# A change to a kernel

A Trainium2 kernel in Tile. Each change is traced through the code before it is run; then its result is given, and at the end why.

## The reference

~~~python
import numpy as np
def setup_inputs():
    m, k, n = 4096, 4096, 4096
    return {
        "a": np.random.randn(m, k).astype(np.float32),
        "b": np.random.randn(k, n).astype(np.float32),
    }
def reference(a: np.ndarray, b: np.ndarray) -> np.ndarray:
    x = np.matmul(a, b)
    return 0.5 * x * (1 + np.tanh(np.sqrt(2 / np.pi) * (x + 0.044715 * x**3)))
import ml_dtypes as _ml_dtypes
import numpy as _np
_setup_inputs, _reference = setup_inputs, reference
def setup_inputs():
    def given(v):
        return v.astype(_np.float32) if getattr(v, "dtype", None) == _np.float64 else v
    return {name: given(v) for name, v in _setup_inputs().items()}
def reference(**inputs):
    out = _reference(**inputs)
    one = not isinstance(out, (tuple, list))
    got = [_np.asarray(v).astype(t) for v, t in zip([out] if one else out, ['float32'])]
    return got[0] if one else tuple(got)
import numpy as _np_drawn
_drawn = setup_inputs
def setup_inputs():
    _np_drawn.random.seed(234168313)
    return _drawn()
~~~

## The kernel

This version passes the check below.

~~~python
from contextlib import ExitStack
import concourse.bass as bass
import concourse.tile as tile
from concourse import mybir
from concourse._compat import with_exitstack
F32 = mybir.dt.float32
F16 = mybir.dt.float16
BF16 = mybir.dt.bfloat16
U32 = mybir.dt.uint32
I32 = mybir.dt.int32
ACT = mybir.ActivationFunctionType
ALU = mybir.AluOpType
AX = mybir.AxisListType
P = 128
Q = 32
NC = 512
KC = 1024
NJ = KC // P
RUN = KC // 4
RT = 4
TM = RT * P
AHEAD = 2
PRODUCTS = [
    ("Y", "11", ("12", "22", 1)),
    ("X", ("11", "12", -1), "22"),
    ("X", ("12", "22", -1), ("21", "22", 1)),
    ("X", ("11", "22", -1), ("11", "22", -1)),
    ("X", "22", ("21", "11", 1)),
    ("Y", ("22", "21", -1), "11"),
    ("Y", ("21", "11", -1), ("11", "12", 1)),
]
NP = len(PRODUCTS)
QPH = 4
SQUARE_MAX = 2.0**26
A_LOW, A_RATIO = 2.0**-8, 16.0
B_LOW, B_RATIO = 2.0**-13, 64.0
TOTAL_MAX = 2.0**60
def general_path(tc, a, b, out):
    nc = tc.nc
    M, K = a.shape
    _, N = b.shape
    NCHK = K // KC
    a_v = a.rearrange("(x mm) (c g r) -> c g mm x r", mm=Q, g=4, r=RUN)
    b_v = b.rearrange("(c p j) n -> c p j n", p=P, j=NJ)
    with ExitStack() as ctx:
        pool = ctx.enter_context(tc.tile_pool(name="gen", bufs=2))
        psum_pool = ctx.enter_context(tc.tile_pool(name="gps", bufs=2, space=bass.MemoryType.PSUM))
        with tc.For_i(0, N, NC) as n0:
            bc = pool.tile([P, NCHK, NJ, NC], BF16, name="gB", tag="gB")
            for c in range(NCHK):
                nc.gpsimd.dma_start(out=bc[:, c, :, :], in_=b_v[c, :, :, bass.ds(n0, NC)])
            for t in range(M // P):
                at = pool.tile([P, NCHK, NJ, P], BF16, name="gA", tag="gA")
                for c in range(NCHK):
                    s = pool.tile([P, 4, RUN], BF16, name="gS", tag="gS")
                    for g in range(4):
                        nc.gpsimd.dma_start(
                            out=s[g * Q : (g + 1) * Q, :, :], in_=a_v[c, g, :, 4 * t : 4 * t + 4, :]
                        )
                    nc.vector.transpose(
                        at[:, c, :, :].rearrange("p j (mb q) -> p j mb q", q=Q),
                        s.rearrange("p mb (q j) -> p j mb q", j=NJ),
                    )
                acc = psum_pool.tile([P, NC], F32, name="gacc", tag="gacc")
                for c in range(NCHK):
                    for j in range(NJ):
                        nc.tensor.matmul(
                            acc[:, :], at[:, c, j, :], bc[:, c, j, :],
                            start=(c == 0 and j == 0), stop=(c == NCHK - 1 and j == NJ - 1),
                        )
                y = pool.tile([P, NC], F32, name="gy", tag="gy")
                nc.scalar.activation(y[:, :], acc[:, :], ACT.Gelu_apprx_tanh)
                nc.sync.dma_start(out=out[t * P : (t + 1) * P, bass.ds(n0, NC)], in_=y[:, :])
@with_exitstack
def half_path(
    ctx: ExitStack,
    tc: tile.TileContext,
    a: bass.AP,
    b: bass.AP,
    out: bass.AP,
):
    nc = tc.nc
    M, K = a.shape
    _, N = b.shape
    MH, KH, NH = M // 2, K // 2, N // 2
    NMB = MH // TM
    NNB = NH // NC
    CH = KH // KC
    pool = ctx.enter_context(tc.tile_pool(name="sb", bufs=1))
    psum_pool = ctx.enter_context(tc.tile_pool(name="psum", bufs=1, space=bass.MemoryType.PSUM))
    dram_pool = ctx.enter_context(tc.tile_pool(name="dram", bufs=1, space=bass.MemoryType.DRAM))
    n_seg = M * K // (P * RUN)
    stat_a = pool.tile([P, n_seg], F32, name="stat_a", tag="stat_a")
    stat_b = pool.tile([P, 3, 2 * NNB], F32, name="stat_b", tag="stat_b")
    segments = iter(range(n_seg))
    checks = iter(range(2 * NNB))
    a_v = a.rearrange("(x mm) (c g r) -> c g mm x r", mm=Q, g=4, r=RUN)
    b_v = b.rearrange("(c p j) n -> c p j n", p=P, j=NJ)
    a_tiles, b_tiles = {}, {}
    a_slot = {"11": 0, "12": 1, "22": 2, "21": 3}
    b_slot = {"12": 0, "22": 1, "21": 2, "11": 3}
    staged = {}
    def load_a(mb, quad, c):
        ih, kh = int(quad[0]) - 1, int(quad[1]) - 1
        x0 = (ih * MH + mb * TM) // Q
        s = pool.tile([P, TM // Q, RUN], F16, name="stage", tag="stage", bufs=2)
        for g in range(4):
            nc.gpsimd.dma_start(
                out=s[g * Q : (g + 1) * Q, :, :],
                in_=a_v[kh * CH + c, g, :, x0 : x0 + TM // Q, :],
            )
        staged[mb, quad, c] = s
    def turn_a(mb, quad, c):
        s = staged.pop((mb, quad, c))
        t = pool.tile([P, NJ // 2, TM * 2], F16, name="aT", tag=f"aT{a_slot[quad]}{c}")
        src = s.bitcast(U32).rearrange("p mb (q jj) -> p jj mb q", q=Q)
        dst = t.bitcast(U32).rearrange("p jj (mb q) -> p jj mb q", q=Q)
        nc.vector.transpose(dst, src)
        a_tiles[mb, quad, c] = t
        for x in range(TM // Q):
            k = next(segments)
            junk = pool.tile([P, RUN], BF16, name="junk", tag="junk")
            nc.scalar.activation(
                junk[:, :], s[:, x, :], ACT.Square, accum_out=stat_a[:, k : k + 1]
            )
    def load_b(nb, quad, c):
        kh, jh = int(quad[0]) - 1, int(quad[1]) - 1
        n0 = jh * NH + nb * NC
        t = pool.tile([P, NJ, NC], F16, name="bR", tag=f"bR{b_slot[quad]}{c}")
        nc.gpsimd.dma_start(out=t[:, :, :], in_=b_v[kh * CH + c, :, :, n0 : n0 + NC])
        b_tiles[nb, quad, c] = t
    def part(tiles, blk, quad, q):
        t = tiles[blk, quad, q // 2].rearrange("p x y -> p (x y)")
        w = 4 * NC
        return t[:, (q % 2) * w : (q % 2 + 1) * w]
    energy, squares = {}, {}
    W = 2 * NC
    def square_b(nb, quad, c, h):
        src = b_tiles[nb, quad, c].rearrange("p x y -> p (x y)")[:, h * W : (h + 1) * W]
        half = quad[1]
        if half not in energy:
            t = energy[half] = pool.tile([P, W], BF16, name="energy", tag=f"energy{half}")
        else:
            t = pool.tile([P, W], BF16, name="square", tag="square", bufs=2)
            squares.setdefault(half, []).append(t)
        nc.scalar.activation(t[:, :], src, ACT.Square)
    def add_squares():
        for half in squares:
            for t in squares[half]:
                tt(energy[half], energy[half], t, ALU.add)
        squares.clear()
    def weigh_b():
        for half in sorted(energy):
            k, t = next(checks), energy[half]
            nc.vector.tensor_tensor(out=t[:, :NC], in0=t[:, :NC], in1=t[:, NC:], op=ALU.add)
            for r, op in enumerate((ALU.max, ALU.min, ALU.add)):
                nc.vector.tensor_reduce(
                    out=stat_b[:, r, k : k + 1], in_=t[:, :NC], axis=AX.X, op=op
                )
        energy.clear()
    def gather():
        s = pool.tile([P, 6], F32, name="seen", tag="seen")
        for r, op in enumerate((ALU.max, ALU.min, ALU.add)):
            nc.vector.tensor_reduce(out=s[:, r : r + 1], in_=stat_a[:, :], axis=AX.X, op=op)
            nc.vector.tensor_reduce(out=s[:, 3 + r : 4 + r], in_=stat_b[:, r, :], axis=AX.X, op=op)
        d = dram_pool.tile([P, 6], F32, name="seen_d", tag="seen_d")
        nc.sync.dma_start(out=d[:, :], in_=s[:, :])
        return d
    def verdict(d):
        row = {}
        for f in (0, 3):
            row[f] = pool.tile([P, W], BF16, name="row", tag=f"energy{1 + f // 3}").bitcast(F32)
            row[f] = row[f][0:1, : 3 * P].rearrange("o (p f) -> o p f", f=3)
            nc.sync.dma_start(
                out=row[f], in_=d.rearrange("(o p) f -> o p f", o=1)[:, :, f : f + 3]
            )
        v = pool.tile([1, 6], F32, name="v", tag="v")
        for r, op in enumerate((ALU.max, ALU.min, ALU.add)):
            for f in (r, 3 + r):
                nc.vector.tensor_reduce(
                    out=v[:, f : f + 1], in_=row[f - r][:, :, r], axis=AX.X, op=op
                )
        ok = pool.tile([1, 9], F32, name="ok", tag="ok")
        k = 0
        for f, low, ratio in ((0, A_LOW, A_RATIO), (3, B_LOW, B_RATIO)):
            for src, bound, op in (
                (f, SQUARE_MAX, ALU.is_le), (f + 1, low, ALU.is_ge), (f + 2, TOTAL_MAX, ALU.is_le)
            ):
                nc.vector.tensor_scalar(
                    out=ok[:, k : k + 1], in0=v[:, src : src + 1], scalar1=bound, scalar2=None, op0=op
                )
                k += 1
            nc.vector.tensor_scalar(
                out=v[:, f + 1 : f + 2], in0=v[:, f + 1 : f + 2], scalar1=ratio, scalar2=None, op0=ALU.mult
            )
            nc.vector.tensor_tensor(
                out=ok[:, k : k + 1], in0=v[:, f : f + 1], in1=v[:, f + 1 : f + 2], op=ALU.is_le
            )
            k += 1
        nc.vector.tensor_reduce(out=ok[:, 8:9], in_=ok[:, 0:8], axis=AX.X, op=ALU.min)
        flag = pool.tile([1, 1], I32, name="flag", tag="flag")
        nc.vector.tensor_copy(out=flag[:, :], in_=ok[:, 8:9])
        return flag
    sums = {}
    def make_sums(mb, nb, s, q):
        _, oa, ob = PRODUCTS[s]
        got = []
        for tiles, blk, o, tag in ((a_tiles, mb, oa, "aS"), (b_tiles, nb, ob, "bS")):
            if isinstance(o, str):
                got.append(part(tiles, blk, o, q))
                continue
            t = pool.tile([P, 4 * NC], F16, name=tag, tag=tag, bufs=AHEAD + 1)
            nc.vector.tensor_tensor(
                out=t[:, :], in0=part(tiles, blk, o[0], q), in1=part(tiles, blk, o[1], q),
                op=ALU.add if o[2] > 0 else ALU.subtract,
            )
            got.append(t)
        sums[mb, nb, s, q] = got
    groups = []
    order = list(range(NNB))
    for mb in range(NMB):
        groups += [(mb, nb) for nb in order]
        order = order[-1:] + order[:-1]
    banks = {}
    post = {}
    def multiply(gi, s, q):
        mb, nb = groups[gi]
        chain = PRODUCTS[s][0]
        first = q == 0 and (s == 0 or s == 1)
        sa, sb = sums.pop((mb, nb, s, q))
        sa = sa.rearrange("p (jj m e) -> p jj m e", jj=2, e=2)
        sb = sb.rearrange("p (kt n) -> p kt n", n=NC)
        for i in range(RT):
            if first:
                par = (gi + (chain == "Y")) % 2
                banks[chain, i] = psum_pool.tile([P, NC], F32, name=f"acc{chain}", tag=f"bank{par}{i}")
            for j in range(4):
                nc.tensor.matmul(
                    banks[chain, i][:, :],
                    sa[:, j // 2, i * P : (i + 1) * P, j % 2],
                    sb[:, j, :],
                    start=first and j == 0,
                    stop=q == QPH - 1 and j == 3,
                    skip_group_check=True,
                )
            if q == QPH - 1:
                settle(gi, s, i)
    def keep(tag, src, bufs):
        t = pool.tile([P, NC], F32, name=tag, tag=tag, bufs=bufs)
        nc.scalar.copy(out=t[:, :], in_=src[:, :])
        return t
    def emit(gi, i, ih, jh, y, src):
        mb, nb = groups[gi]
        nc.scalar.activation(y[:, :], src[:, :], ACT.Gelu_apprx_tanh)
        r0 = ih * MH + mb * TM + i * P
        c0 = jh * NH + nb * NC
        nc.sync.dma_start(out=out[r0 : r0 + P, c0 : c0 + NC], in_=y[:, :])
    def new_y():
        return pool.tile([P, NC], F32, name="y", tag="y", bufs=4)
    def tt(o, x, y, op):
        nc.vector.tensor_tensor(out=o[:, :], in0=x[:, :], in1=y[:, :], op=op)
    def settle(gi, s, i):
        X, Y = banks.get(("X", i)), banks.get(("Y", i))
        if s == 1:
            m5 = keep("m5", X, 2)
            y = new_y()
            tt(y, Y, m5, ALU.subtract)
            emit(gi, i, 0, 1, y, y)
        elif s == 2:
            post["x7", i] = keep("x7", X, RT)
        elif s == 3:
            x1 = post["x1", i] = keep("x1", X, RT)
            x7 = post["x7", i]
            tt(x7, x1, x7, ALU.subtract)
            tt(x1, Y, x1, ALU.subtract)
        elif s == 4:
            y = new_y()
            emit(gi, i, 0, 0, y, X)
            x1 = post["x1", i]
            tt(x1, X, x1, ALU.add)
        elif s == 5:
            y = new_y()
            tt(y, post.pop(("x1", i)), Y, ALU.subtract)
            emit(gi, i, 1, 0, y, y)
        elif s == 6:
            y = new_y()
            tt(y, Y, post.pop(("x7", i)), ALU.add)
            emit(gi, i, 1, 1, y, y)
    before = {}
    def at(gi, s, q, fn, *args):
        before.setdefault((gi * NP + s) * QPH + q, []).append((fn, args))
    def load_and_turn(gi, quad, c):
        load_a(0, quad, c)
        turn_a(0, quad, c)
    first = -AHEAD * QPH
    T0 = -3
    for c in range(CH):
        at(0, 0, T0 + 2 * c, load_a, 0, "11", c)
        at(0, 0, T0 + 2 * c, load_b, 0, "12", c)
        at(0, 0, T0 + 2 * c, load_b, 0, "22", c)
        at(0, 0, T0 + 2 * c, turn_a, 0, "11", c)
    for c in range(CH):
        at(0, 0, c, load_a, 0, "12", c)
        at(0, 0, 1 + 2 * c, turn_a, 0, "12", c)
    for c in range(CH):
        at(0, 0, 2 + c, load_a, 0, "22", c)
        at(0, 0, 2 + c, load_b, 0, "21", c)
        at(0, 1, 1 + 2 * c, turn_a, 0, "22", c)
    for c in range(CH):
        at(0, 1, c, load_b, 0, "11", c)
    for c in range(CH):
        at(0, 1, 2 + c, load_a, 0, "21", c)
        at(0, 2, 1 + 2 * c, turn_a, 0, "21", c)
    nxt_b = {"12": "22", "22": "21", "21": "12", "11": "11"}
    nxt_a = {"11": "12", "12": "22", "22": "11", "21": "21"}
    def move_slots(slots, nxt):
        old = dict(slots)
        for quad in slots:
            slots[quad] = old[nxt[quad]]
    for gi in range(len(groups) - 1):
        (mb, nb), (mb1, nb1) = groups[gi], groups[gi + 1]
        na, nbb = mb1 != mb, nb1 != nb
        if na:
            at(gi, 3, 0, move_slots, a_slot, nxt_a)
        if nbb:
            at(gi, 3, 0, move_slots, b_slot, nxt_b)
        for c in range(CH):
            if nbb:
                at(gi, 3, 2 * c + 1, load_b, nb1, "12", c)
                at(gi, 4, 2 * c + 1, load_b, nb1, "22", c)
                at(gi, 6, 2 * c + 1, load_b, nb1, "21", c)
            if na:
                at(gi, 4, c, load_a, mb1, "11", c)
                at(gi, 5, 2 * c, turn_a, mb1, "11", c)
                at(gi, 5, 2 * c + 1, load_a, mb1, "12", c)
                at(gi, 6, 2 * c, turn_a, mb1, "12", c)
                at(gi, 6, 2 * c + 1, load_a, mb1, "22", c)
                at(gi + 1, 0, 2 * c + 1, turn_a, mb1, "22", c)
                at(gi + 1, 1, c, load_a, mb1, "21", c)
                at(gi + 1, 3 + c, 0, turn_a, mb1, "21", c)
            if nbb:
                at(gi, 6, 2 * c + 1, load_b, nb1, "11", c)
    for mb in range(NMB):
        gi = mb * NNB + 1
        nb = groups[gi][1]
        pieces = [(quad, c, h) for quad in ("22", "12", "21", "11") for c in range(CH) for h in range(NJ // 2)]
        for x, piece in enumerate(pieces):
            n = x // 2 if x < 16 else x - 8
            at(gi, n // QPH, n % QPH, square_b, nb, *piece)
            at(gi, (n + 1) // QPH, (n + 1) % QPH, add_squares)
        at(gi, 6, 2, weigh_b)
    said = {}
    def ask():
        said["seen"] = gather()
    def answer():
        said["flag"] = verdict(said["seen"])
    def read():
        said["value"] = nc.values_load(
            said["flag"][0:1, 0:1], min_val=0, max_val=1,
            skip_runtime_bounds_check_because="a comparison's result",
        )
    at(len(groups) - 2, 0, 0, ask)
    at(len(groups) - 2, 3, 0, answer)
    at(len(groups) - 1, 0, 0, read)
    with tc.manual_schedule():
        steps = [(gi, s, q) for gi in range(len(groups)) for s in range(NP) for q in range(QPH)]
        for n in range(T0, len(steps)):
            for fn, args in before.get(n, ()):
                fn(*args)
            if 0 <= n + AHEAD < len(steps):
                gi, s, q = steps[n + AHEAD]
                make_sums(*groups[gi], s, q)
            if n >= 0:
                multiply(*steps[n])
    return said["value"]
def kernel_body(tc: tile.TileContext, a: bass.AP, b: bass.AP, out: bass.AP):
    stands = half_path(tc, a, b, out)
    with tc.If(stands == 0):
        general_path(tc, a, b, out)
_INS = ['a', 'b']
_OUTS = [((4096, 4096), 'float32')]
def kernel(**inputs):
    import numpy as _np
    import concourse.bacc as _bacc
    import concourse.tile as _tile
    from concourse import mybir as _mybir
    from concourse.bass_utils import run_bass_kernel_spmd as _run
    nc = _bacc.Bacc("TRN2", target_bir_lowering=False, num_devices=1)
    arrays, args = {}, []
    for name in _INS:
        a = _np.ascontiguousarray(inputs[name])
        if a.dtype.kind in "iu":
            a = a.astype(_np.int64)
        arrays[f"in_{name}_dram"] = a
        args.append(nc.dram_tensor(f"in_{name}_dram", a.shape, _mybir.dt.from_np(a.dtype), kind="ExternalInput").ap())
    for i, (shape, dtype) in enumerate(_OUTS):
        dt = _mybir.dt.from_np(_np.dtype(dtype))
        args.append(nc.dram_tensor(f"out_{i}_dram", shape, dt, kind="ExternalOutput").ap())
    with _tile.TileContext(nc) as tc:
        kernel_body(tc, *args)
    r = _run(nc, [arrays], core_ids=[0])
    got = tuple(r.results[0][f"out_{i}_dram"] for i in range(len(_OUTS)))
    return got[0]
~~~

## The check

Each version is built for the chip and then run in the instruction-level simulator with its race detector on. The run must end, and the outputs must be finite and agree with the reference within bounds. A version can fail by a data race, a semaphore race, a deadlock, NaN or inf, wrong values, a read of memory that it has not written, or a refusal by the build. The simulator fills memory that was never written with NaN and refuses most reads of bytes that still belong to an earlier tile. Tile gives a tile its slot at its first write; tiles of one tag take their slots in the order in which the code first writes them, while other ready work may be reordered; a deadlock over slots is found when the kernel is built. The race detector takes semaphore waits and drains, with what follows from them, as order. Queue order serves between TensorE's matmuls and transposes, except in the row-tile case below; on another engine it does not order a compute instruction's write after an earlier compute instruction's read, whatever the distance. It also counts as data races, when nothing orders them, two engines on one PSUM bank and 32-partition quadrant, reads included; two matmuls from different row tiles of one tiling mode into one bank and quadrant; and two Pool instructions in which different Q7 cores both read or both write the same 16 partitions, the cores being counted from each operand's start partition. A wait on an engine's compute instruction covers its earlier compute instructions. Most reads of SBUF or PSUM bytes last written under another tensor's name are refused, padding included.

## Change 1, to the kernel above

~~~diff
--- before.py
+++ after.py
@@ -32,8 +32,8 @@
 NP = len(PRODUCTS)
 QPH = 4
 SQUARE_MAX = 2.0**26
-A_LOW, A_RATIO = 2.0**-8, 16.0
-B_LOW, B_RATIO = 2.0**-13, 64.0
+SQUARE_MIN = 2.0**-6
+RATIO = 4.0
 TOTAL_MAX = 2.0**60
 def general_path(tc, a, b, out):
     nc = tc.nc
@@ -89,13 +89,14 @@
     pool = ctx.enter_context(tc.tile_pool(name="sb", bufs=1))
     psum_pool = ctx.enter_context(tc.tile_pool(name="psum", bufs=1, space=bass.MemoryType.PSUM))
     dram_pool = ctx.enter_context(tc.tile_pool(name="dram", bufs=1, space=bass.MemoryType.DRAM))
-    n_seg = M * K // (P * RUN)
-    stat_a = pool.tile([P, n_seg], F32, name="stat_a", tag="stat_a")
-    stat_b = pool.tile([P, 3, 2 * NNB], F32, name="stat_b", tag="stat_b")
-    segments = iter(range(n_seg))
-    checks = iter(range(2 * NNB))
+    NX = TM // Q
+    stats = {
+        which: pool.tile([P, 2 * n * NX], F32, name=f"stat_{which}", tag=f"stat_{which}")
+        for which, n in (("a", NMB), ("b", NNB))
+    }
+    checks = {which: iter(range(stats[which].shape[1] // NX)) for which in stats}
     a_v = a.rearrange("(x mm) (c g r) -> c g mm x r", mm=Q, g=4, r=RUN)
-    b_v = b.rearrange("(c p j) n -> c p j n", p=P, j=NJ)
+    b_v = b.rearrange("(c g jj q e) n -> c g e q jj n", g=4, q=Q, e=2, jj=NJ // 2)
     a_tiles, b_tiles = {}, {}
     a_slot = {"11": 0, "12": 1, "22": 2, "21": 3}
     b_slot = {"12": 0, "22": 1, "21": 2, "11": 3}
@@ -113,56 +114,58 @@
     def turn_a(mb, quad, c):
         s = staged.pop((mb, quad, c))
         t = pool.tile([P, NJ // 2, TM * 2], F16, name="aT", tag=f"aT{a_slot[quad]}{c}")
-        src = s.bitcast(U32).rearrange("p mb (q jj) -> p jj mb q", q=Q)
+        src = s.bitcast(U32).rearrange("p mb (jj q) -> p jj mb q", q=Q)
         dst = t.bitcast(U32).rearrange("p jj (mb q) -> p jj mb q", q=Q)
         nc.vector.transpose(dst, src)
         a_tiles[mb, quad, c] = t
-        for x in range(TM // Q):
-            k = next(segments)
-            junk = pool.tile([P, RUN], BF16, name="junk", tag="junk")
-            nc.scalar.activation(
-                junk[:, :], s[:, x, :], ACT.Square, accum_out=stat_a[:, k : k + 1]
-            )
     def load_b(nb, quad, c):
         kh, jh = int(quad[0]) - 1, int(quad[1]) - 1
         n0 = jh * NH + nb * NC
         t = pool.tile([P, NJ, NC], F16, name="bR", tag=f"bR{b_slot[quad]}{c}")
-        nc.gpsimd.dma_start(out=t[:, :, :], in_=b_v[kh * CH + c, :, :, n0 : n0 + NC])
+        for g in range(4):
+            for e in range(2):
+                nc.gpsimd.dma_start(
+                    out=t[g * Q : (g + 1) * Q, e::2, :],
+                    in_=b_v[kh * CH + c, g, e, :, :, n0 : n0 + NC],
+                )
         b_tiles[nb, quad, c] = t
     def part(tiles, blk, quad, q):
         t = tiles[blk, quad, q // 2].rearrange("p x y -> p (x y)")
         w = 4 * NC
         return t[:, (q % 2) * w : (q % 2 + 1) * w]
-    energy, squares = {}, {}
+    energy, squares = {}, []
     W = 2 * NC
-    def square_b(nb, quad, c, h):
-        src = b_tiles[nb, quad, c].rearrange("p x y -> p (x y)")[:, h * W : (h + 1) * W]
-        half = quad[1]
+    def square(which, blk, quad, c, h):
+        src = (a_tiles if which == "a" else b_tiles)[blk, quad, c]
+        src = src.rearrange("p x y -> p (x y)")[:, h * W : (h + 1) * W]
+        half = quad[which == "b"]
         if half not in energy:
             t = energy[half] = pool.tile([P, W], BF16, name="energy", tag=f"energy{half}")
         else:
             t = pool.tile([P, W], BF16, name="square", tag="square", bufs=2)
-            squares.setdefault(half, []).append(t)
+            squares.append((half, t))
         nc.scalar.activation(t[:, :], src, ACT.Square)
     def add_squares():
-        for half in squares:
-            for t in squares[half]:
-                tt(energy[half], energy[half], t, ALU.add)
+        for half, t in squares:
+            tt(energy[half], energy[half], t, ALU.add)
         squares.clear()
-    def weigh_b():
+    def weigh(which):
         for half in sorted(energy):
-            k, t = next(checks), energy[half]
-            nc.vector.tensor_tensor(out=t[:, :NC], in0=t[:, :NC], in1=t[:, NC:], op=ALU.add)
-            for r, op in enumerate((ALU.max, ALU.min, ALU.add)):
-                nc.vector.tensor_reduce(
-                    out=stat_b[:, r, k : k + 1], in_=t[:, :NC], axis=AX.X, op=op
-                )
+            k, t = next(checks[which]), energy[half]
+            pair = t.rearrange("p (m e) -> p e m", e=2) if which == "a" else t.rearrange("p (e m) -> p e m", e=2)
+            u = pool.tile([P, W], BF16, name="square", tag="square", bufs=2)
+            nc.vector.tensor_tensor(out=u[:, :NC], in0=pair[:, 0, :], in1=pair[:, 1, :], op=ALU.add)
+            nc.vector.transpose(u[:, NC:], u[:, :NC])
+            nc.vector.tensor_reduce(
+                out=stats[which][:, k * NX : (k + 1) * NX],
+                in_=u[:, NC:].rearrange("p (x q) -> p x q", q=Q), axis=AX.X, op=ALU.add,
+            )
         energy.clear()
     def gather():
         s = pool.tile([P, 6], F32, name="seen", tag="seen")
         for r, op in enumerate((ALU.max, ALU.min, ALU.add)):
-            nc.vector.tensor_reduce(out=s[:, r : r + 1], in_=stat_a[:, :], axis=AX.X, op=op)
-            nc.vector.tensor_reduce(out=s[:, 3 + r : 4 + r], in_=stat_b[:, r, :], axis=AX.X, op=op)
+            for f, which in ((r, "a"), (3 + r, "b")):
+                nc.vector.tensor_reduce(out=s[:, f : f + 1], in_=stats[which][:, :], axis=AX.X, op=op)
         d = dram_pool.tile([P, 6], F32, name="seen_d", tag="seen_d")
         nc.sync.dma_start(out=d[:, :], in_=s[:, :])
         return d
@@ -182,16 +185,16 @@
                 )
         ok = pool.tile([1, 9], F32, name="ok", tag="ok")
         k = 0
-        for f, low, ratio in ((0, A_LOW, A_RATIO), (3, B_LOW, B_RATIO)):
+        for f in (0, 3):
             for src, bound, op in (
-                (f, SQUARE_MAX, ALU.is_le), (f + 1, low, ALU.is_ge), (f + 2, TOTAL_MAX, ALU.is_le)
+                (f, SQUARE_MAX, ALU.is_le), (f + 1, SQUARE_MIN, ALU.is_ge), (f + 2, TOTAL_MAX, ALU.is_le)
             ):
                 nc.vector.tensor_scalar(
                     out=ok[:, k : k + 1], in0=v[:, src : src + 1], scalar1=bound, scalar2=None, op0=op
                 )
                 k += 1
             nc.vector.tensor_scalar(
-                out=v[:, f + 1 : f + 2], in0=v[:, f + 1 : f + 2], scalar1=ratio, scalar2=None, op0=ALU.mult
+                out=v[:, f + 1 : f + 2], in0=v[:, f + 1 : f + 2], scalar1=RATIO, scalar2=None, op0=ALU.mult
             )
             nc.vector.tensor_tensor(
                 out=ok[:, k : k + 1], in0=v[:, f : f + 1], in1=v[:, f + 1 : f + 2], op=ALU.is_le
@@ -249,6 +252,11 @@
         t = pool.tile([P, NC], F32, name=tag, tag=tag, bufs=bufs)
         nc.scalar.copy(out=t[:, :], in_=src[:, :])
         return t
+    waiting = []
+    def flush():
+        for args in waiting:
+            emit(*args)
+        waiting.clear()
     def emit(gi, i, ih, jh, y, src):
         mb, nb = groups[gi]
         nc.scalar.activation(y[:, :], src[:, :], ACT.Gelu_apprx_tanh)
@@ -263,9 +271,10 @@
         X, Y = banks.get(("X", i)), banks.get(("Y", i))
         if s == 1:
             m5 = keep("m5", X, 2)
+            flush()
             y = new_y()
             tt(y, Y, m5, ALU.subtract)
-            emit(gi, i, 0, 1, y, y)
+            waiting.append((gi, i, 0, 1, y, y))
         elif s == 2:
             post["x7", i] = keep("x7", X, RT)
         elif s == 3:
@@ -281,36 +290,30 @@
         elif s == 5:
             y = new_y()
             tt(y, post.pop(("x1", i)), Y, ALU.subtract)
-            emit(gi, i, 1, 0, y, y)
+            flush()
+            waiting.append((gi, i, 1, 0, y, y))
         elif s == 6:
             y = new_y()
             tt(y, Y, post.pop(("x7", i)), ALU.add)
-            emit(gi, i, 1, 1, y, y)
+            flush()
+            waiting.append((gi, i, 1, 1, y, y))
     before = {}
     def at(gi, s, q, fn, *args):
         before.setdefault((gi * NP + s) * QPH + q, []).append((fn, args))
-    def load_and_turn(gi, quad, c):
-        load_a(0, quad, c)
-        turn_a(0, quad, c)
-    first = -AHEAD * QPH
     T0 = -3
-    for c in range(CH):
-        at(0, 0, T0 + 2 * c, load_a, 0, "11", c)
-        at(0, 0, T0 + 2 * c, load_b, 0, "12", c)
-        at(0, 0, T0 + 2 * c, load_b, 0, "22", c)
-        at(0, 0, T0 + 2 * c, turn_a, 0, "11", c)
-    for c in range(CH):
-        at(0, 0, c, load_a, 0, "12", c)
-        at(0, 0, 1 + 2 * c, turn_a, 0, "12", c)
-    for c in range(CH):
-        at(0, 0, 2 + c, load_a, 0, "22", c)
-        at(0, 0, 2 + c, load_b, 0, "21", c)
-        at(0, 1, 1 + 2 * c, turn_a, 0, "22", c)
-    for c in range(CH):
-        at(0, 1, c, load_b, 0, "11", c)
-    for c in range(CH):
-        at(0, 1, 2 + c, load_a, 0, "21", c)
-        at(0, 2, 1 + 2 * c, turn_a, 0, "21", c)
+    for step, quads in (
+        (-3, ("A11 0", "B12 0", "B22 0", "T11 0", "A11 1", "B12 1", "B22 1")),
+        (0, ("T11 1", "A12 0", "A12 1")),
+        (2, ("T12 0", "A22 0", "B21 0")),
+        (4, ("T12 1", "A22 1", "B21 1", "B11 0")),
+        (6, ("T22 0", "B11 1", "A21 0")),
+        (8, ("T22 1", "A21 1")),
+        (18, ("T21 0",)),
+        (20, ("T21 1",)),
+    ):
+        for what in quads:
+            fn = {"A": load_a, "B": load_b, "T": turn_a}[what[0]]
+            at(0, 0, step, fn, 0, what[1:3], int(what[4]))
     nxt_b = {"12": "22", "22": "21", "21": "12", "11": "11"}
     nxt_a = {"11": "12", "12": "22", "22": "11", "21": "21"}
     def move_slots(slots, nxt):
@@ -341,14 +344,18 @@
             if nbb:
                 at(gi, 6, 2 * c + 1, load_b, nb1, "11", c)
     for mb in range(NMB):
-        gi = mb * NNB + 1
-        nb = groups[gi][1]
-        pieces = [(quad, c, h) for quad in ("22", "12", "21", "11") for c in range(CH) for h in range(NJ // 2)]
-        for x, piece in enumerate(pieces):
-            n = x // 2 if x < 16 else x - 8
-            at(gi, n // QPH, n % QPH, square_b, nb, *piece)
-            at(gi, (n + 1) // QPH, (n + 1) % QPH, add_squares)
-        at(gi, 6, 2, weigh_b)
+        for which, gi in (("b", mb * NNB + 1), ("a", mb * NNB + 2)):
+            blk = groups[gi][which == "b"]
+            pieces = [
+                (quad, c, h) for quad in ("22", "12", "21", "11")
+                for c in range(CH) for h in range(NJ // 2)
+            ]
+            n_two = len(pieces) - NP * QPH + 2
+            for x, piece in enumerate(pieces):
+                n = max(x // 2, x - n_two)
+                at(gi, n // QPH, n % QPH, square, which, blk, *piece)
+                at(gi, (n + 1) // QPH, (n + 1) % QPH, add_squares)
+            at(gi, 6, 2, weigh, which)
     said = {}
     def ask():
         said["seen"] = gather()
@@ -370,8 +377,10 @@
             if 0 <= n + AHEAD < len(steps):
                 gi, s, q = steps[n + AHEAD]
                 make_sums(*groups[gi], s, q)
+            flush()
             if n >= 0:
                 multiply(*steps[n])
+        flush()
     return said["value"]
 def kernel_body(tc: tile.TileContext, a: bass.AP, b: bass.AP, out: bass.AP):
     stands = half_path(tc, a, b, out)
~~~

### Trace

1. The diff, in order.
- Constants: `SQUARE_MIN`, `RATIO` replace four bounds.
- `stats` holds two [128, 2·n·16] F32 tiles, with `checks` per operand. `b_v` is re-split.
- `turn_a` source becomes `(jj q)`, and its Square loop with `junk` goes.
- `load_b` issues eight DMAs.
- `square` serves a and b; `weigh` adds, transposes and reduces through tag `square`.
- `gather` reads both stats tiles, and `verdict` uses the new bounds.
- `waiting`/`flush` delay `emit`.
- The prologue becomes a table.
- The statistics schedule gains "a" at `mb * NNB + 2`.
- `flush()` calls are added in the step loop.

2. Do a and b still agree on k? In the stage tile, partition group g holds r = 0..255. The U32 view has 128 words, split `(jj q)` with jj = 4, q = 32, so a word is r = 64jj + 2q + e. After the 32x32 transpose, partition 32g+q holds k = 256g + 64jj + 2q + e. `b_v` splits 1024 as g·jj·q·e = 4·4·32·2, the same k, and writes `e::2`, so j = 2jj + e. `multiply` uses `j // 2` and `j % 2`. The contraction matches.

3. `load_b` operands: out is [32, 4, 512] at partitions 0, 32, 64, 96, and in is [q, jj, n] of the same shape. The cast fp32 to fp16 is issued from GpSimd, which the Trainium skill's DMA page requires for a cast. The eight pieces cover all 128 partitions and all eight j. Closed.

4. Prologue by hand, with `make_sums` running at n+2.
- n=-2 makes s0 q0 from a11, b12, b22 of c0, all there at -3. n=0 makes q2 with `T11 1` just run.
- n=2 (s1 q0) needs a12 c0: `T12 0` at 2. n=4 needs `T12 1` at 4.
- n=6 (s2) needs `T22 0` and `B21 0`. n=8 needs `T22 1` and `B21 1`.
- n=10 (s3) needs b11 c0, loaded at 4. n=12 needs c1, loaded at 6.
- n=18 (s5) needs `T21 0` at 18, and n=20 needs `T21 1`.
- Stage, two slots: A11 0, A11 1, then A12 0 after T11 0 and A12 1 after T11 1. At 2, T12 0 frees one for A22 0, and so on, with each turn before the reusing load.
No slot cycle here.

5. `flush`: y has four slots. A y computed by `tt` is queued, then emitted before the next y of its kind or at the next step's `flush()`. At s=4 the new y is emitted at once while at most one older y waits, and that one is flushed before `multiply`. `Y` is read by `tt` at the same place as before, so bank release does not move. The final `flush()` empties the list.

6. `weigh` operands: the energy tile is [128,1024] BF16. For a, pairs over e are adjacent; for b, the halves are 512 apart. Sum goes to `u[:, :512]`, 16 blocks of 32 are transposed into `u[:, 512:]`, and a reduce over q gives 16 F32 columns. All are SBUF and VectorE. Each reduction covers 32 positions per block. `square` tag, two slots: each square is added at the next step before new ones are made, and the last adds stand at n=26 ahead of `weigh`. Space shrinks: stats fall from 2048+96 bytes to 512+512, and junk goes.

7. Indices: NMB = 2048/512 = 4, NNB = 4, NX = 16. Each stats tile has 128 columns, so `checks` yields 8; `weigh` runs four times per operand with two halves, taking 8. For b, gi = 1, 5, 9, 13 give nb = 1, 0, 3, 2, all four. For a, gi = 2, 6, 10, 14 give mb = 0..3.

8. When do the last statistics finish relative to `ask`? `len(groups)` is 16, so `at(len(groups) - 2, 0, 0, ask)` is gi 14 step 0, and `answer` is gi 14, s=3, q=0, step 12. Neither line is in the diff. In the old code the last `weigh_b` was at gi 13, step 26, and the last a segments were turned at gi 13 (12+1), s=4, so all was done before gi 14. Now the last `weigh("a")` is at gi 14, step 26. At `gather`, only 6 of 8 a checks have been taken, so `stats["a"]` columns 96..127 are unwritten, yet `in_=stats[which][:, :]` reads all 128. A run that reached it would fail on a read of memory that it has not written.

9. What of tags energy1 and energy2 at gi 14? `verdict` allocates `row` with `tag=f"energy{1 + f // 3}"`, tags energy1 and energy2, in a pool of `bufs=1`. For a at gi 14 there are 2·4·4 = 32 pieces and `n_two` = 32-28+2 = 6.
- x=0 (quad 22, half "2") is at n=0, so energy2 is first written there.
- x=8 (quad 12, half "1") is at n=4, so energy1 is first written there.
- x=18 is at n=12 and x=31 at n=25. `add_squares` updates the energies through n=26, and `weigh` reads both at 26.
At step 12 both slots are held by live energy tiles whose remaining accesses are written later.

10. Can those later accesses run first? The first write of `row[0]` is a DMA that needs energy1 released, meaning after `weigh` at step 26. VectorE's reduce into `v` from `row` stands at step 12, ahead of the VectorE adds and `weigh` of steps 13 to 26, under `tc.manual_schedule()`, whose name and use put instructions in written order. So the DMA waits on VectorE work behind a reduce that waits on the DMA. Previously gi 13's weigh ended the energies first, so this cycle is new.

11. Weighing: the slot cycle is certain from the counts and is met while the kernel is built. The unwritten columns of step 8 are equally certain but are seen only in a run. If the scheduler could defer `verdict` past step 26, the second would be met instead. The forecast is a deadlock over energy1/energy2 slots at build, with the unwritten read as runner-up.

Verdict before the run: it deadlocks (chance of passing: 2 in 100).

### Result

The version deadlocked.

~~~text
DeadlockException: Deadlock detected!
Tile row_11052 (needed by I-11053, InstDMACopy from kernel.py::177) is waiting for a slot of tag 'energy1' of pool 'sb' (bufs=1); all of that tag's slots are held by energy_10829.
Tile square_11130 (needed by I-11131, InstActivation from kernel.py::147) is waiting for a slot of tag 'square' (without tag= or offset=, a tile's tag is its name) of pool 'sb' (bufs=2); all of that tag's slots are held by square_11050, square_11107.
Tile bR_11150 (needed by I-11151, InstDMACopy from kernel.py::127) is waiting for a slot of tag 'bR01' of pool 'sb' (bufs=1); all of that tag's slots are held by bR_10428.
If the tiles on a line above must be live at the same time, raise bufs= for their tag or give some of them another tag.
  line 408, in kernel: with _tile.TileContext(nc) as tc:
~~~

## Trying a fix

Steps 8 to 10 found this fault: `row_11052` is the `row` that `verdict` writes at group 14, step 12, and `energy_10829` still holds `energy1` until `weigh("a")` at step 26. Moving `ask` and `answer` into group 15, with `read` later in it, also completes `stats["a"]` before `gather`.

~~~diff
--- before.py
+++ after.py
@@ -367,7 +367,7 @@
             skip_runtime_bounds_check_because="a comparison's result",
         )
-    at(len(groups) - 2, 0, 0, ask)
-    at(len(groups) - 2, 3, 0, answer)
-    at(len(groups) - 1, 0, 0, read)
+    at(len(groups) - 1, 0, 0, ask)
+    at(len(groups) - 1, 3, 0, answer)
+    at(len(groups) - 1, 6, 0, read)
     with tc.manual_schedule():
         steps = [(gi, s, q) for gi in range(len(groups)) for s in range(NP) for q in range(QPH)]
~~~

Statistics end at group 14, step 26, so in group 15 no energy tile holds the slots of `row` and all 128 columns of `stats["a"]` are written. The `square` and `bR01` waits lay behind the same cycle and should go. No space is added. The read still follows the verdict. What remains is a fault that the deadlock hid, in the new DMA splits, the in-tile transpose of `weigh` or the delayed `emit`; their counts come out right. Chance of passing: 88 in 100.

The patched version passed the check.

The run confirms that the moved calls cure the fault for the check; the patched version was not run on a chip. No line of the statistics is undone. It gives up distance from the end: `ask` and `answer` each stand one group later, and `read` now stands four steps before the end instead of 28. Separate tags for `row` alone would still leave `gather` ahead of the last `weigh("a")`, with columns 96 to 127 of `stats["a"]` unwritten.

## Why change 1 failed

By the statement of the check, a slot is given at a tile's first write, and a deadlock over slots is found at build. With `bufs=1`, the holder's last use therefore has to be reachable without the waiter. Before the change the last `weigh_b` stood in group 13, step 26, ahead of `ask` and `answer`. The second rule is the check's too: every column that `gather` reads needs a write first.

On a chip. The build stops while the instructions are being ordered, so no program exists and nothing reaches a chip.

The trace in hindsight. The forecast was right. Steps 9 and 10 decided it.

Step 8 says the last a segments "were turned at gi 13 (12+1), s=4". The turn is `at(gi + 1, 3 + c, 0, ...)` with gi = 11, so it is group 12, s=4. Step 5 says a y is "emitted before the next y of its kind". At s=5 and s=6 the code runs `new_y()` and `tt` first and `flush()` after. Neither alters the finding.

Step 8's second fault was never reached, because the build stopped. The patched version lacks it, because `ask` follows the last `weigh`. Step 10 inferred from the name `tc.manual_schedule()` that order is kept, and the deadlock agrees.

To carry over. When a change adds or delays a pass whose tiles can fill all the slots of a tag that another tile needs, here one slot, compare the step of the pass's last use of its tiles with the step of that tile's first write, including unchanged schedule lines outside the diff. Check in the same way that a reader of its results comes after the last write of what it reads.
